# A change to a kernel

A Trainium2 kernel in raw Bass. Each change is traced through the code before it is run; then its result is given, and at the end why.

## The inputs

From the reference program:

~~~python
D_MODEL = 1024
BATCH = 1
SEQ = 512
DEPTH = 1
A_HEADS = 8
A_HEAD_DIM = 64
A_WIDTH = A_HEADS * A_HEAD_DIM
IDX_HEADS = 8
IDX_DIM = 32
TOPK_MAX = 256
DSA_BLOCK = 64
S5_WIDTH = 512
S5_GROUP = 16
S5_GROUPS = S5_WIDTH // S5_GROUP
S5_STATE = 64
DT_MIN = 0.001
DT_MAX = 0.1
GLA_HEADS = 4
GLA_DK = 64
GLA_DV = 128
GLA_QK = GLA_HEADS * GLA_DK
GLA_VW = GLA_HEADS * GLA_DV
GLA_RANK = 16
GLA_TAU = 16.0
GLA_CHUNK = 64
N_BRANCH = 3
BRANCH_WIDTH = 512
D_FF = 2816
CONV_W = 3
EPS = 1e-6
IN_SPLITS = (A_WIDTH, A_WIDTH, A_WIDTH,
             IDX_HEADS * IDX_DIM, IDX_DIM, IDX_HEADS,
             S5_WIDTH,
             GLA_QK, GLA_QK, GLA_VW, GLA_VW,
             GLA_RANK,
             N_BRANCH * D_MODEL)
D_IN = sum(IN_SPLITS)
kernel_name = 'hybrid_gated_dsa_s5_gla_trunk'
~~~

The reference program's inputs, by name, type and shape:

~~~text
x: float32 [1, 512, 1024]
c: float32 [1, 1024]
mix_mod_w: float32 [1, 1024, 3072]
mix_mod_b: float32 [1, 3072]
mix_pre_g: float32 [1, 1024]
mix_post_g: float32 [1, 1024]
w_in: float32 [1, 1024, 6968]
s5_lam_re: float32 [1, 32, 64]
s5_lam_im: float32 [1, 32, 64]
s5_log_dt: float32 [1, 32]
s5_b_re: float32 [1, 32, 64, 16]
s5_b_im: float32 [1, 32, 64, 16]
s5_c_re: float32 [1, 32, 16, 64]
s5_c_im: float32 [1, 32, 16, 64]
s5_d: float32 [1, 512]
s5_w_glu: float32 [1, 512, 1024]
gla_w_gate: float32 [1, 16, 256]
gla_b_gate: float32 [1, 256]
gla_norm_g: float32 [1, 4, 128]
w_branch: float32 [1, 3, 512, 1024]
w_out: float32 [1, 1024, 1024]
ffn_mod_w: float32 [1, 1024, 3072]
ffn_mod_b: float32 [1, 3072]
ffn_pre_g: float32 [1, 1024]
ffn_post_g: float32 [1, 1024]
ffn_w_up: float32 [1, 1024, 5632]
ffn_conv_w: float32 [1, 3, 5632]
ffn_conv_b: float32 [1, 5632]
ffn_w_down: float32 [1, 2816, 1024]
~~~

## The kernel

This version passes the check below. Parts that the changes do not touch are left out, as marked.

~~~python
from contextlib import ExitStack
import math
import concourse.bass as bass
from concourse import mybir
F32 = mybir.dt.float32
F32R = mybir.dt.float32r
U32 = mybir.dt.uint32
ALU = mybir.AluOpType
ACT = mybir.ActivationFunctionType
AX = mybir.AxisListType
P = 128
T = 512
D = 1024
NT = T // P
NK = D // P
HA, DH = 8, 64
HI, DI = 8, 32
TOPK = min(256, T // 4)
BW = 512
NB = BW // P
NBR = 3
SG, SP_, SN = 32, 16, 64
GP = SG // 2
L = P // SP_
NM = T // L
GH, GDK, GDV, GC = 4, 64, 128, 64
NC = T // GC
RANK = 16
TAU = 16.0
FF = 2816
NF = FF // P
EPS = 1e-6
BIG = 1.0e30
TAKEN = -3.4e38
NEVER = -3.3e38
C_AQ, C_AK, C_AV, C_IQ, C_IK, C_IW = 0, 512, 1024, 1536, 1792, 1824
C_U, C_GQ, C_GK, C_GV, C_GR, C_LR, C_GL = 1832, 2344, 2600, 2856, 3368, 3880, 3896
V_MB, V_PRE, V_POST, V_C, V_SD, V_GB, V_GN, V_FMB, V_FPRE, V_FPOST = 0, 24, 32, 40, 48, 52, 54, 58, 82, 90
V_CW, V_CB, V_LR, V_LI, V_N = 98, 230, 274, 290, 306
RING = 3
SW = 256
def count_up(parts):
    at, n = {}, 0
    for name, uses in parts:
        at[name] = n
        n += uses
    return at
SLAB = count_up([("mod", 8), ("iq", 1), ("u", 2), ("q", 2), ("k", 2), ("v", 2), ("modg", 4), ("gq", 1), ("gk", 1),
                 ("gv", 2), ("gr", 2), ("glu", 2), ("merge", 24), ("out", 4), ("up", 22), ("down", 11), ("end", 0)])
PARTS = ((0, 0), (0, 1), (1, 0))
ACC = count_up([("x", NK), ("iq", 2), ("ik", 1), ("lr", 1), ("iw", 1), ("u", 4), ("q", 4), ("k", 4), ("v", 4),
                ("gq", 2), ("gk", 2), ("gv", 4), ("gr", 4), ("glu", 8), ("merge", 48), ("out", 8), ("up", 44),
                ("down", 4), ("xo", 8)])
SIDE = count_up([("vec", 1), ("ctr", 2), ("mod", 1), ("dots", 24), ("w1", 8), ("lag", 2), ("shift", 8), ("state", 4),
                 ("modg", 1), ("y", 4), ("z", 2), ("att", 64), ("ya", 4), ("kt", 2), ("kv", 4), ("gatt", 4),
                 ("o", 4), ("ot", 4), ("fmod", 12), ("down", 3)])
SLOW = count_up([("rms0", 1), ("pv", 4), ("rms1", 1), ("rms2", 1), ("down", 1), ("rms3", 1)])
def s_use(i):
    return SIDE["att"] + max(2 * i - 1, 0)
def pt_use(i):
    return SIDE["att"] + min(2 * i + 2, 2 * NT * HA - 1)
DOWN_ORDER = (7, 0, 1, 2, 3, 4, 5, 6)
class Steps:
    def __init__(self, eng, sem):
        self.eng, self.sem, self.n = eng, sem, 0
    def do(self, ins):
        ins.then_inc(self.sem, 1)
        self.n += 1
    def settle(self):
        self.eng.wait_ge(self.sem, self.n)
def trunk_kernel(nc, x, c, mix_mod_w, mix_mod_b, mix_pre_g, mix_post_g, w_in, s5_lam_re, s5_lam_im, s5_log_dt,
# ... lines 72 to 75 left out
    with ctx:
        def sb(name, shape, dt=F32):
            return ctx.enter_context(nc.sbuf_tensor(name, shape, dt))
        def sem(name):
            return ctx.enter_context(nc.semaphore(name))
        def sems(name, n):
            return [sem(f"{name}{i}") for i in range(n)]
        with ExitStack() as early:
            def region(stack, name, shape, dt=F32):
                return stack.enter_context(nc.sbuf_tensor(name, shape, dt))
# ... lines 86 to 102 left out
        fmod_slab = sb("fmod_slab", [P, NK, SW])
# ... lines 104 to 115 left out
        vT = sb("vT", [P, V_N])
        ident = sb("ident", [P, P])
        wide = sb("wide", [P, (L - 1) * SP_ + P])
        mean = sb("mean", [P, P])
        chunkmask = sb("chunkmask", [P, P])
        csil = sb("csil", [P, NK])
        mod = sb("mod", [P, 24])
        fmod = sb("fmod", [P, 24])
        pre = sb("pre", [P, NK])
        post = sb("post", [P, NK])
# ... lines 126 to 136 left out
        sc = sb("sc", [P, 28, GP])
        gemv = sb("gemv", [P, 2, SW])
        bank = [ctx.enter_context(nc.psum_tensor(f"bank{i}", [P, 512], F32)) for i in range(8)]
        x_keep = nc.dram_tensor("x_keep", (P, NK, T), F32).ap()
        u_dram = nc.dram_tensor("u_dram", (SG, SP_, L, NM), F32).ap()
        y_dram = nc.dram_tensor("y_dram", (SG, SP_, L, NM), F32).ap()
        def tiles(region, n):
            return region.rearrange("p (a t) -> p a t", a=n)
# ... lines 145 to 147 left out
        xtok = a_w1t[:, 0:4096].rearrange("p (a d) -> p a d", a=NT)
        xT = tiles(a_w1, NK)
        sq = tiles(a_wk[:, 0:1024], 2)
        rb = a_wk[:, 1024:1536]
# ... lines 152 to 158 left out
        w1 = a_w1.rearrange("p (c g n) -> p c g n", c=2, g=GP)
# ... lines 160 to 168 left out
        lag = a_s5[:, 2048:2560]
        crow = a_q[:, 0:1024].rearrange("p (c r d n) -> p c r d n", c=2, r=4, d=2)
        gq, gk, cum, e1 = (tiles(a_w1[:, 1024 * i:1024 * i + 1024], 2) for i in range(4))
# ... lines 172 to 176 left out
        gatt = a_tmp.rearrange("p (h t q) -> p h t q", h=GH, t=NT)
# ... lines 178 to 187 left out
        slab_in = sems("slab_in", RING)
        slab_used = sem("slab_used")
# ... lines 190 to 196 left out
        fmod_in = sem("fmod_in")
        gemv_k = sem("gemv_k")
        acc_done = sem("acc_done")
        acc_out = sems("acc_out", 4)
        side_done = sem("side_done")
        side_out = sems("side_out", 3)
# ... lines 203 to 205 left out
        x_in, vec_in, c_in, b_in, dt_in, small_in = (sem(n) for n in (
            "x_in", "vec_in", "c_in", "b_in", "dt_in", "small_in"))
        x_kept, x_back, u_store, ub_in, y_store, y_in, out_st = (sem(n) for n in (
            "x_kept", "x_back", "u_store", "ub_in", "y_store", "y_in", "out_st"))
        consts = sem("consts")
# ... lines 211 to 213 left out
        c_sig, c_silu = sem("c_sig"), sem("c_silu")
        mod_ready, post_ready = sem("mod_ready"), sem("post_ready")
        hx, h_ready = sem("hx"), sem("h_ready")
# ... lines 217 to 234 left out
        def acc(n):
            return bank[n % 4]
        def side(n):
            return bank[4 + n % 3]
        slow = bank[7]
        def acc_read(eng, n):
            eng.wait_ge(acc_done, n + 1)
        def acc_copied(eng, n):
            eng.wait_ge(acc_out[n % 4], n // 4 + 1)
        def side_read(eng, n):
            eng.wait_ge(side_done, n + 1)
        def side_copied(eng, n):
            eng.wait_ge(side_out[n % 3], n // 3 + 1)
        def slow_read(eng, n):
            eng.wait_ge(slow_done, n + 1)
        def slow_copied(eng, n):
            eng.wait_ge(slow_out, n + 1)
        def down_bank(m):
            if m < 4:
                return acc(ACC["down"] + m)
            return side(SIDE["down"] + m - 4) if m < 7 else slow
        def slab_k(s, cols=SW):
            return ring[:, s % RING, :].rearrange("p (k n) -> p k n", n=cols)
        def rows(w):
            return w.rearrange("(k p) n -> p k n", p=P)
        def split_no(s):
            return s - SLAB["merge"]
        block = ctx.enter_context(nc.Block())
        def o_part(b):
            return og[:, 2 * (b // 2):2 * (b // 2) + 2, :].rearrange("p t (h d e) -> p t d h e", h=2, d=2)[:, :, b % 2]
        @block.sync
        def _(sp):
            def load(s, view, src):
                if s >= RING:
                    sp.wait_ge(slab_used, s - RING + 1)
                sp.dma_start(view, src).then_inc(slab_in[s % RING], 16)
            def slabs(name, w, col, n):
                for j in range(n):
                    load(SLAB[name] + j, slab_k(SLAB[name] + j), rows(w[:, col + SW * j:col + SW * j + SW]))
            def half_slabs(name, w, col):
                for j in range(2):
                    load(SLAB[name] + j, slab_k(SLAB[name] + j, BW), rows(w[BW * j:BW * j + BW, col:col + BW]))
            win = w_in[0]
            slabs("mod", mix_mod_w[0], 0, 8)
            slabs("iq", win, C_IQ, 1)
            slabs("u", win, C_U, 2)
            slabs("q", win, C_AQ, 2)
            slabs("k", win, C_AK, 2)
            half_slabs("v", win, C_AV)
            slabs("modg", mix_mod_w[0], 2 * D, 4)
            slabs("gq", win, C_GQ, 1)
            slabs("gk", win, C_GK, 1)
            half_slabs("gv", win, C_GV)
            slabs("gr", win, C_GR, 2)
            for j in range(2):
                load(SLAB["glu"] + j, slab_k(SLAB["glu"] + j, BW), rows(s5_w_glu[0][:, BW * j:BW * j + BW]))
            for n in range(SIDE["o"], SIDE["o"] + 4):
                side_read(sp, n)
            with sp.Fori(1, 3) as it:
                for step in range(6):
                    jj, i = step // NBR, step % NBR
                    for m, (w, kt, col) in enumerate(((win, NK, C_GL + D * i), (w_branch[0, i], NB, 0))):
                        s = SLAB["merge"] + 2 * step + m
                        sp.wait_ge(slab_used, it * 12 + (s - RING + 1 - 12))
                        sp.dma_start(slab_k(s)[:, 0:kt, :], rows(w[:, bass.ds(it * (2 * SW) + (col + SW * (jj - 2)), SW)])
                                     ).then_inc(slab_in[s % RING], 16)
                    sp.wait_ge(gemv_k, it * (6 * NK) + NK * (step - 6 + 1))
                    sp.dma_start(fmod_slab[:, :, :], rows(ffn_mod_w[0][:, bass.ds(it * (6 * SW) + SW * (step - 6), SW)])
                                 ).then_inc(fmod_in, 16)
            slabs("out", w_out[0], 0, 4)
            up = ffn_w_up[0]
            with sp.Fori(0, 3) as it:
                for m in range(6):
                    s, half, pair = SLAB["up"] + m, m % 2, m // 2
                    at = sp.snap(it * (3 * SW) + (FF * half + SW * pair))
                    free = sp.snap(it * 6 + (s - RING + 1))
                    sp.wait_ge(slab_used, free)
                    sp.dma_start(slab_k(s), rows(up[:, bass.ds(at, SW)])).then_inc(slab_in[s % RING], 16)
            for m in range(18, 22):
                s, col = SLAB["up"] + m, FF * (m % 2) + SW * (m // 2)
                load(s, slab_k(s), rows(up[:, col:col + SW]))
            for j in range(NF // 2):
                s = SLAB["down"] + j
                load(s, slab_k(s, D), rows(ffn_w_down[0][2 * P * j:2 * P * j + 2 * P, :]))
            for tt in range(NT):
                for half in range(2):
                    acc_copied(sp, ACC["xo"] + 2 * tt + half)
                sp.dma_start(out[0, P * tt:P * tt + P, :], xo[:, tt, :]).then_inc(out_st, 16)
            sp.wait_ge(out_st, 16 * NT)
        @block.gpsimd
        def _(pool):
            st = Steps(pool, gstep)
            small = rows(w_in[0])
            for half in range(2):
                for cc, w in enumerate((s5_c_re, s5_c_im)):
                    pool.dma_start(crow[:, cc, :, half, :],
                                   w[0].rearrange("(r g) p n -> (g p) r n", r=4)).then_inc(c_in, 16)
            for cc, w in enumerate((s5_b_re, s5_b_im)):
                pool.dma_start(brow[:, cc, :, :], w[0].rearrange("(g d) n p -> (d n) g p", d=2)).then_inc(b_in, 16)
            for at, col, n in ((4 * DI, C_IW, HI), (4 * DI + HI, C_LR, RANK), *((DI * r, C_IK, DI) for r in range(4))):
                pool.dma_start(wsmall[:, :, at:at + n], small[:, :, col:col + n]).then_inc(small_in, 16)
            pool.dma_start(wgate[:, :], gla_w_gate[0]).then_inc(small_in, 16)
            st.do(pool.memset(ident[:, :], 0.0))
            st.do(pool.memset(wide[:, :], 0.0))
            st.do(pool.memset(chunkmask[:, :], 1.0))
            pool.memset(mean[:, :], 1.0 / D).then_inc(consts, 1)
            st.settle()
            for m, width in ((ident, P), (wide, (L - 1) * SP_ + P)):
# ... lines 343 to 348 left out
            for k in range(NK - 4, NK):
                acc_copied(pool, ACC["x"] + k)
            pool.dma_start(x_keep, xT).then_inc(x_kept, 16)
            pool.wait_ge(s5_pow, 1)
            side_copied(pool, SIDE["ctr"])
# ... lines 354 to 411 left out
            cols = vT[:, V_CW:V_CW + 8 * NF].rearrange("p (j h n) -> p j h n", j=4, h=2)
# ... lines 413 to 424 left out
        def _(act):
            st = Steps(act, astep)
            def copy(dst, src, signal, scale=1.0):
                act.activation(dst, src, ACT.Copy, scale=scale).then_inc(signal, 1)
            def acc_copy(n, dst, src=None, scale=1.0):
                acc_read(act, n)
                copy(dst, acc(n)[:, :] if src is None else src, acc_out[n % 4], scale)
            def side_copy(n, dst, src=None, scale=1.0):
                side_read(act, n)
                copy(dst, side(n)[:, :] if src is None else src, side_out[n % 3], scale)
            def squares(k, src, norm, signal):
                if k >= 2:
                    act.wait_ge(sq_used, (NK - 1) * norm + k - 1)
                act.activation(sq[:, k % 2], src, ACT.Square).then_inc(signal, 1)
            def root(name):
                slow_copied(act, SLOW[name])
                act.activation(rb, rb, ACT.Sqrt).then_inc(rms_root, 1)
            act.dma_start(xtok, x[0].rearrange("(a p) d -> p a d", p=P)).then_inc(x_in, 16)
            at = 0
            for v, n in ((mix_mod_b, 24), (mix_pre_g, 8), (mix_post_g, 8), (c, 8), (s5_d, 4), (gla_b_gate, 2),
                         (gla_norm_g, 4), (ffn_mod_b, 24), (ffn_pre_g, 8), (ffn_post_g, 8)):
                src = v[0] if n != 4 or v.shape[-1] != GDV else v[0].rearrange("a b -> (a b)")
                act.dma_start(vrow[at:at + n, 0, :], src.rearrange("(a b) -> a b", b=P)).then_inc(vec_in, 16)
                at += n
            taps_rows = ffn_conv_w[0].rearrange("j (n b) -> (j n) b", b=P)
# ... lines 450 to 455 left out
            log_dt = sc[:, 24:26, :].rearrange("p a g -> p (a g)")
            act.dma_start(log_dt, s5_log_dt[0].partition_broadcast(P)).then_inc(dt_in, 16)
            act.wait_ge(dt_in, 16)
# ... lines 459 to 462 left out
            side_copy(SIDE["vec"], vT[:, :], side(SIDE["vec"])[:, 0:V_N])
            side_copied(act, SIDE["vec"])
            act.activation(csil[:, :], vT[:, V_C:V_C + NK], ACT.Sigmoid).then_inc(c_sig, 1)
# ... lines 466 to 477 left out
            for k in range(NK):
                n = ACC["x"] + k
                acc_read(act, n)
                st.do(act.activation(xT[:, k], acc(n)[:, :], ACT.Copy))
                squares(k, acc(n)[:, :], 0, acc_out[n % 4])
            act.wait_ge(s5_ang, 1)
            act.activation(sc[:, 4, :], sc[:, 2, :], ACT.Exp).then_inc(s5_trig, 1)
            act.wait_ge(s5_ang, 2)
            act.activation(sc[:, 6, :], sc[:, 7, :], ACT.Sin).then_inc(s5_trig, 1)
            act.activation(sc[:, 5, :], sc[:, 3, :], ACT.Sin).then_inc(s5_trig, 1)
            root("rms0")
            act.wait_ge(mod_ready, 1)
            for k in range(NK):
                act.wait_ge(hx, k + 1)
                act.activation(hT[:, k], hT[:, k], ACT.Identity, scale=pre[:, k:k + 1],
                               bias=mod[:, k:k + 1]).then_inc(h_ready, 1)
# ... lines 494 to 586 left out
            def top(s, per=0, it=0, kt=NK):
                act.wait_ge(slab_in[s % RING], it * (16 * per // RING) + 16 * (s // RING + 1))
                if split_no(s) >= 2:
                    act.wait_ge(slab_used, it * per + (s - 1))
                act.activation(w_hi[:, split_no(s) % 2, 0:kt * SW], ring[:, s % RING, 0:kt * SW], ACT.Copy
                               ).then_inc(w_top, 1)
# ... lines 593 to 647 left out
            def ff_top_part(j):
                act.wait_ge(ff_ready, 2 + 2 * j + 2)
                act.activation(ff_hi[:, j % 2], arena[:, 2 * T * j:2 * T * j + 2 * T], ACT.Copy).then_inc(ff_top, 1)
# ... lines 651 to 678 left out
        def _(dve):
            st = Steps(dve, vstep)
            tt_, ts, stt = dve.tensor_tensor, dve.tensor_scalar, dve.scalar_tensor_tensor
            def cmul(out_r, out_i, ar, ai, br, bi, t):
                st.do(tt_(t[0], ar, br, ALU.mult))
                st.do(tt_(t[1], ai, bi, ALU.mult))
                st.do(tt_(t[2], ar, bi, ALU.mult))
                st.do(tt_(t[3], ai, br, ALU.mult))
                st.settle()
                st.do(tt_(out_r, t[0], t[1], ALU.subtract))
                st.do(tt_(out_i, t[2], t[3], ALU.add))
            def inverse_rms(norm, n):
                slow_read(dve, n)
                ts(rb, slow[:, :], EPS, None, ALU.add).then_inc(slow_out, 1)
                dve.wait_ge(rms_root, norm + 1)
                dve.reciprocal(rb, rb).then_inc(rinv, 1)
                dve.wait_ge(rinv, norm + 1)
            S = [sc[:, i, :] for i in range(28)]
            side_copied(dve, SIDE["vec"])
            dve.wait_ge(c_sig, 1)
            tt_(csil[:, :], csil[:, :], vT[:, V_C:V_C + NK], ALU.mult).then_inc(c_silu, 1)
            lr, li = vT[:, V_LR:V_LR + GP], vT[:, V_LI:V_LI + GP]
            dve.wait_ge(dt_exp, 2)
# ... lines 702 to 706 left out
            ROUND = 1.5 * 2.0 ** 23
# ... lines 708 to 760 left out
            inverse_rms(0, SLOW["rms0"])
            for k in range(NK):
                tt_(hT[:, k], xT[:, k], rb, ALU.mult).then_inc(hx, 1)
            dve.wait_ge(x_in, 16)
            acc_copied(dve, ACC["x"] + NK - 1)
            for i in range(L):
# ... lines 767 to 770 left out
            side_read(dve, SIDE["mod"])
            tt_(mod[:, 0:16], side(SIDE["mod"])[:, 0:16], vT[:, V_MB:V_MB + 16], ALU.add
                ).then_inc(side_out[SIDE["mod"] % 3], 1)
            side_copied(dve, SIDE["mod"])
            stt(pre[:, :], mod[:, 8:16], 1.0, vT[:, V_PRE:V_PRE + NK], ALU.add, ALU.mult).then_inc(mod_ready, 1)
# ... lines 776 to 856 left out
            side_read(dve, SIDE["modg"])
            tt_(mod[:, 16:24], side(SIDE["modg"])[:, 0:8], vT[:, V_MB + 16:V_MB + 24], ALU.add
                ).then_inc(side_out[SIDE["modg"] % 3], 1)
            side_copied(dve, SIDE["modg"])
            tt_(post[:, :], mod[:, 16:24], vT[:, V_POST:V_POST + NK], ALU.mult).then_inc(post_ready, 1)
            for a in range(GH):
                n = ACC["gr"] + a
                dve.wait_ge(r_sig, a + 1)
                tt_(sr[:, a], sr[:, a], acc(n)[:, :], ALU.mult).then_inc(acc_out[n % 4], 1)
            for a in range(2):
                n = SIDE["z"] + a
# ... lines 868 to 947 left out
            for b in range(4):
                for i in range(2):
                    v, col = o_part(b)[:, i], 16 + 4 * b + 2 * i
                    tt_(v, v, stat[:, col:col + 2].unsqueeze(2).broadcast_to([P, 2, GDV]), ALU.mult).then_inc(o_norm, 1)
            def rest(s, per=0, it=0, kt=NK):
                dve.wait_ge(w_top, it * per + (split_no(s) + 1))
                tt_(w_lo[:, s % RING, 0:kt * SW], ring[:, s % RING, 0:kt * SW],
                    w_hi[:, split_no(s) % 2, 0:kt * SW].bitcast(F32), ALU.subtract).then_inc(w_ready, 1)
            dve.sem_inc(gemv_k, NK)
            slow_read(dve, SLOW["pv"] + NT - 1)
# ... lines 958 to 970 left out
            def modulate(part, slab, count, it=0, per=0):
                for k in range(NK):
                    if k == 0:
                        ts(part, slab[:, 0, :], csil[:, 0:1], None, ALU.mult).then_inc(gemv_k, 1)
                    else:
                        dve.wait_ge(gemv_k, it * per + (count + k))
                        stt(part, slab[:, k, :], csil[:, k:k + 1], part, ALU.mult, ALU.add).then_inc(gemv_k, 1)
            with dve.Fori(0, 2) as it:
                for step in range(6):
                    jj, i = step // NBR, step % NBR
                    dve.wait_ge(fmod_in, it * 96 + 16 * (step + 1))
                    n = SIDE["fmod"] + step
                    dve.wait_ge(side_out[(n - 2) % 3], it * 2 + ((n - 2) // 3 + 1))
                    modulate(gemv[:, step % 2], fmod_slab, NK * (step + 1), it, 6 * NK)
                    for q in range(2):
                        n = ACC["merge"] + 4 * step + q
                        m = merged[:, bass.ds(it * 4 + (2 * jj + q), 1), :].squeeze(1)
                        dve.wait_ge(acc_done, it * 24 + (n + 3))
                        dve.wait_ge(acc_out[n % 4], it * 6 + (n // 4 + 1))
                        dst = m if i == 0 else mtmp
# ... lines 991 to 1010 left out
            for s in range(SLAB["out"] + 2, SLAB["out"] + 4):
                rest(s)
            for step in range(9, 12):
                side_copied(dve, SIDE["fmod"] + step)
            st.do(tt_(fpost[:, :], fmod[:, 16:24], vT[:, V_FPOST:V_FPOST + NK], ALU.mult))
            stt(fpre[:, :], fmod[:, 8:16], 1.0, vT[:, V_FPRE:V_FPRE + NK], ALU.add, ALU.mult).then_inc(fmod_ready, 1)
            def residual(factor, signal):
                for k in range(NK):
                    st.do(tt_(yT[:, k], yT[:, k], rb, ALU.mult))
                for k in range(NK):
                    dve.wait_ge(vstep, st.n - NK + k + 1)
                    stt(x1[:, k], yT[:, k], factor[:, k:k + 1], x1[:, k], ALU.mult, ALU.add).then_inc(signal, 1)
            inverse_rms(1, SLOW["rms1"])
            dve.wait_ge(x_back, 16)
# ... lines 1025 to 1053 left out
            def ff_rest(j):
                dve.wait_ge(ff_top, j + 1)
                tt_(ff_lo[:, j % 2], arena[:, 2 * T * j:2 * T * j + 2 * T], ff_hi[:, j % 2].bitcast(F32), ALU.subtract
                    ).then_inc(ff_split, 1)
# ... lines 1058 to 1073 left out
        def _(pe):
            def mm(dst, w, moving, start, stop, signal=None, **kw):
                ins = pe.matmul(dst, w, moving, start=start, stop=stop, **kw)
                if signal is not None:
                    ins.then_inc(signal, 1)
            def take(s):
                pe.wait_ge(slab_in[s % RING], 16 * (s // RING + 1))
            def acc_free(n):
                if n >= 4:
                    acc_copied(pe, n - 4)
            def side_free(n):
                if n >= 3:
                    side_copied(pe, n - 3)
            def channel_tile(n, s, q, moving, kt=NK, cols=SW):
                acc_free(n)
                for k in range(kt):
                    mm(acc(n)[:, :], slab_k(s, cols)[:, k, P * q:P * q + P], moving[:, k], k == 0, k == kt - 1,
                       slab_used if k == 0 and q == 0 else acc_done if k == kt - 1 else None)
            def split_tile(n, s, q, moving, kt=NK, used=True, dst=None):
                for k in range(kt):
                    for i, (wp, mp) in enumerate(PARTS):
                        w = (w_hi[:, split_no(s) % 2], w_lo[:, s % RING])[wp].rearrange("p (k n) -> p k n", n=SW)
                        first, last = k == i == 0, k == kt - 1 and i == 2
                        mm(acc(n)[:, :], w[:, k, P * q:P * q + P], moving[mp][:, k], first, last,
                           acc_done if last else slab_used if first and q == 0 else None)
            def project(name, a):
                s = SLAB[name] + a // 2
                if a % 2 == 0:
                    take(s)
                channel_tile(ACC[name] + a, s, a % 2, hT)
            def token_tiles(name):
                for half in range(2):
                    s = SLAB[name] + half
                    take(s)
                    for tt in range(NT):
                        n = ACC[name] + tt
                        if half == 0:
                            acc_free(n)
                        for k in range(4):
                            mm(acc(n)[:, :], hT[:, 4 * half + k, P * tt:P * tt + P], slab_k(s, BW)[:, k, :],
                               half == k == 0, half == 1 and k == 3,
                               slab_used if tt == k == 0 else acc_done if half == 1 and k == 3 else None)
            def modulate(name, slabs, use):
                side_free(use)
                for j in range(slabs):
                    take(SLAB[name] + j)
                    for q in range(2):
                        for k in range(NK):
                            last = j == slabs - 1 and q == 1 and k == NK - 1
                            mm(side(use)[:, 2 * j + q:2 * j + q + 1], slab_k(SLAB[name] + j)[:, k, P * q:P * q + P],
                               csil[:, k:k + 1], k == 0, k == NK - 1,
                               side_done if last else slab_used if q == k == 0 and SLAB[name] + j else None)
            def sum_squares(k, name):
                mm(slow[:, :], mean[:, :], sq[:, k % 2], k == 0, k == NK - 1,
                   slow_done if k == NK - 1 else sq_used)
            def dots(d):
                n, tt, h = SIDE["dots"] + d, 1 + d // HI, d % HI
                part, w = slice(DI * (h % 4), DI * (h % 4) + DI), P * (tt + 1)
                side_free(n)
                mm(side(n)[:, 0:w], iqT[part, h // 4, P * tt:P * tt + P], ikT[part, 0:w], True, True, side_done)
# ... lines 1134 to 1138 left out
            pe.transpose(side(n)[:, V_CW + P:V_N], vrow[0:V_N - V_CW - P, 2, :],
                         ident[0:V_N - V_CW - P, 0:V_N - V_CW - P]).then_inc(side_done, 1)
            pe.wait_ge(c_in, 64)
            for cc in range(2):
                n = SIDE["ctr"] + cc
                for r in range(4):
                    ins = pe.transpose(side(n)[:, P * r:P * r + P],
                                       crow[:, cc, r].rearrange("p d n -> p (d n)"), ident[:, :])
                ins.then_inc(side_done, 1)
            pe.wait_ge(x_in, 16)
            for k in range(NK + 1):
                if k < NK:
                    n = ACC["x"] + k
                    acc_free(n)
                    for tt in range(NT):
                        ins = pe.transpose(acc(n)[:, P * tt:P * tt + P], xtok[:, tt, P * k:P * k + P], ident[:, :])
                    ins.then_inc(acc_done, 1)
                if k:
                    acc_copied(pe, ACC["x"] + k - 1)
                    sum_squares(k - 1, "rms0")
            pe.wait_ge(c_silu, 1)
            modulate("mod", 8, SIDE["mod"])
            pe.wait_ge(h_ready, NK)
            project("iq", 0)
            project("iq", 1)
            pe.wait_ge(small_in, 16 * 7)
            for name, c0, w in (("ik", 0, P), ("lr", 4 * DI + HI, RANK)):
                n = ACC[name]
# ... lines 1167 to 1216 left out
            modulate("modg", 4, SIDE["modg"])
# ... lines 1218 to 1339 left out
            with pe.Fori(0, 2) as it:
                for step in range(6):
                    i, s = step % NBR, SLAB["merge"] + 2 * step
                    for m, moving, kt in ((0, (h_hi, h_lo), NK), (1, (ys_hi[i], ys_lo[:, i]), NB)):
                        pe.wait_ge(w_ready, it * 12 + (split_no(s) + m + 1))
                        for q in range(2):
                            n = ACC["merge"] + 4 * step + 2 * m + q
                            pe.wait_ge(acc_out[n % 4], it * 6 + n // 4)
                            split_tile(n, s + m, q, moving, kt)
                    n = SIDE["fmod"] + step
                    pe.wait_ge(gemv_k, it * (6 * NK) + NK * (step + 2))
                    pe.wait_ge(side_out[n % 3], it * 2 + n // 3)
                    for q in range(2):
                        mm(side(n)[:, q:q + 1], gemv[:, step % 2, P * q:P * q + P], mean[:, 0:1], True, True,
                           side_done if q else None)
# ... lines 1355 to 1367 left out
            for k in range(NK):
# ... lines 1369 to 1373 left out
            def up_pair(it, pair):
                for r in range(4):
                    n, s = ACC["up"] + 4 * pair + r, SLAB["up"] + 2 * pair + r // 2
                    if r % 2 == 0:
                        pe.wait_ge(w_ready, it * 6 + (split_no(s) + 1))
                    pe.wait_ge(acc_out[n % 4], it * 3 + n // 4)
                    split_tile(n, s, r % 2, (h_hi, h_lo))
# ... lines 1381 to 1420 left out
_INS = ['x', 'c', 'mix_mod_w', 'mix_mod_b', 'mix_pre_g', 'mix_post_g', 'w_in', 's5_lam_re', 's5_lam_im', 's5_log_dt', 's5_b_re', 's5_b_im', 's5_c_re', 's5_c_im', 's5_d', 's5_w_glu', 'gla_w_gate', 'gla_b_gate', 'gla_norm_g', 'w_branch', 'w_out', 'ffn_mod_w', 'ffn_mod_b', 'ffn_pre_g', 'ffn_post_g', 'ffn_w_up', 'ffn_conv_w', 'ffn_conv_b', 'ffn_w_down']
_OUTS = [((1, T, D), 'float32')]
def kernel(**inputs):
# ... lines 1424 to 1429 left out
    for name in _INS:
        a = _np.ascontiguousarray(inputs[name])
        arrays[f"in_{name}_dram"] = a
        args.append(nc.dram_tensor(f"in_{name}_dram", a.shape, _mybir.dt.from_np(a.dtype), kind="ExternalInput").ap())
    for i, (shape, dtype) in enumerate(_OUTS):
        dt = _mybir.dt.from_np(_np.dtype(dtype))
        args.append(nc.dram_tensor(f"out_{i}_dram", shape, dt, kind="ExternalOutput").ap())
# ... lines 1437 to 1440 left out
~~~

## The check

Each version is built for the chip and then run in the instruction-level simulator with its race detector on. The run must end, and the outputs must be finite and agree with the reference within bounds. A version can fail by a data race, a semaphore race, a deadlock, NaN or inf, wrong values, a read of memory that it has not written, or a refusal by the build. The simulator fills memory that was never written with NaN and refuses most reads of bytes that still belong to an earlier tile.

## Change 1, to the kernel above

~~~diff
--- before.py
+++ after.py
@@ -45,15 +45,15 @@
         at[name] = n
         n += uses
     return at
-SLAB = count_up([("mod", 8), ("iq", 1), ("u", 2), ("q", 2), ("k", 2), ("v", 2), ("modg", 4), ("gq", 1), ("gk", 1),
+SLAB = count_up([("mod", 8), ("iq", 1), ("u", 2), ("q", 2), ("k", 2), ("v", 2), ("gq", 1), ("gk", 1),
                  ("gv", 2), ("gr", 2), ("glu", 2), ("merge", 24), ("out", 4), ("up", 22), ("down", 11), ("end", 0)])
 PARTS = ((0, 0), (0, 1), (1, 0))
 ACC = count_up([("x", NK), ("iq", 2), ("ik", 1), ("lr", 1), ("iw", 1), ("u", 4), ("q", 4), ("k", 4), ("v", 4),
                 ("gq", 2), ("gk", 2), ("gv", 4), ("gr", 4), ("glu", 8), ("merge", 48), ("out", 8), ("up", 44),
                 ("down", 4), ("xo", 8)])
-SIDE = count_up([("vec", 1), ("ctr", 2), ("mod", 1), ("dots", 24), ("w1", 8), ("lag", 2), ("shift", 8), ("state", 4),
-                 ("modg", 1), ("y", 4), ("z", 2), ("att", 64), ("ya", 4), ("kt", 2), ("kv", 4), ("gatt", 4),
-                 ("o", 4), ("ot", 4), ("fmod", 12), ("down", 3)])
+SIDE = count_up([("vec", 1), ("mod", 1), ("ctr", 2), ("dots", 24), ("w1", 8), ("lag", 2), ("shift", 8), ("state", 4),
+                 ("y", 4), ("z", 2), ("att", 64), ("ya", 4), ("kt", 2), ("kv", 4), ("gatt", 4),
+                 ("o", 4), ("ot", 4), ("fmod", 12), ("modg", 1), ("down", 3)])
 SLOW = count_up([("rms0", 1), ("pv", 4), ("rms1", 1), ("rms2", 1), ("down", 1), ("rms3", 1)])
 def s_use(i):
     return SIDE["att"] + max(2 * i - 1, 0)
@@ -195,7 +195,8 @@
         h2_top, h2_ready = sem("h2_top"), sem("h2_ready")
         ff_top, ff_split = sem("ff_top"), sem("ff_split")
         fmod_in = sem("fmod_in")
-        gemv_k = sem("gemv_k")
+        fmod_used = sem("fmod_used")
+        mod_k, gemv_k = sem("mod_k"), sem("gemv_k")
         acc_done = sem("acc_done")
         acc_out = sems("acc_out", 4)
         side_done = sem("side_done")
@@ -212,7 +213,7 @@
         rms_root, rinv = sem("rms_root"), sem("rinv")
         sq_ready = sem("sq_ready")
         c_sig, c_silu = sem("c_sig"), sem("c_silu")
-        mod_ready, post_ready = sem("mod_ready"), sem("post_ready")
+        mod_ready = sem("mod_ready")
         hx, h_ready = sem("hx"), sem("h_ready")
         dt_exp, s5_ang, s5_trig, s5_pow = sem("dt_exp"), sem("s5_ang"), sem("s5_trig"), sem("s5_pow")
         s5_tables, w2_ready = sem("s5_tables"), sem("w2_ready")
@@ -281,7 +282,6 @@
             slabs("q", win, C_AQ, 2)
             slabs("k", win, C_AK, 2)
             half_slabs("v", win, C_AV)
-            slabs("modg", mix_mod_w[0], 2 * D, 4)
             slabs("gq", win, C_GQ, 1)
             slabs("gk", win, C_GK, 1)
             half_slabs("gv", win, C_GV)
@@ -290,6 +290,7 @@
                 load(SLAB["glu"] + j, slab_k(SLAB["glu"] + j, BW), rows(s5_w_glu[0][:, BW * j:BW * j + BW]))
             for n in range(SIDE["o"], SIDE["o"] + 4):
                 side_read(sp, n)
+            sp.sem_inc(fmod_used, 1)
             with sp.Fori(1, 3) as it:
                 for step in range(6):
                     jj, i = step // NBR, step % NBR
@@ -298,10 +299,14 @@
                         sp.wait_ge(slab_used, it * 12 + (s - RING + 1 - 12))
                         sp.dma_start(slab_k(s)[:, 0:kt, :], rows(w[:, bass.ds(it * (2 * SW) + (col + SW * (jj - 2)), SW)])
                                      ).then_inc(slab_in[s % RING], 16)
-                    sp.wait_ge(gemv_k, it * (6 * NK) + NK * (step - 6 + 1))
+                    sp.wait_ge(fmod_used, it * 6 + (step - 5))
                     sp.dma_start(fmod_slab[:, :, :], rows(ffn_mod_w[0][:, bass.ds(it * (6 * SW) + SW * (step - 6), SW)])
                                  ).then_inc(fmod_in, 16)
             slabs("out", w_out[0], 0, 4)
+            for j in range(4):
+                sp.wait_ge(fmod_used, 12 + j + 1)
+                sp.dma_start(fmod_slab[:, :, :], rows(mix_mod_w[0][:, 2 * D + SW * j:2 * D + SW * j + SW])
+                             ).then_inc(fmod_in, 16)
             up = ffn_w_up[0]
             with sp.Fori(0, 3) as it:
                 for m in range(6):
@@ -324,6 +329,18 @@
         @block.gpsimd
         def _(pool):
             st = Steps(pool, gstep)
+            st.do(pool.memset(ident[:, :], 0.0))
+            st.do(pool.memset(wide[:, :], 0.0))
+            st.do(pool.memset(chunkmask[:, :], 1.0))
+            pool.memset(mean[:, :], 1.0 / D).then_inc(consts, 1)
+            st.settle()
+            for m, width in ((ident, P), (wide, (L - 1) * SP_ + P)):
+                pool.affine_select(out=m[:, :], in_=m[:, :], compare_op=ALU.not_equal, fill=1.0, base=0,
+                                   pattern=[[-1, width]], channel_multiplier=1).then_inc(consts, 1)
+            st.do(pool.affine_select(out=chunkmask[:, :], in_=chunkmask[:, :], compare_op=ALU.is_ge, fill=0.0,
+                                     base=0, pattern=[[1, P]], channel_multiplier=-1))
+            st.settle()
+            pool.memset(chunkmask[0:GC, GC:P], 0.0).then_inc(consts, 1)
             small = rows(w_in[0])
             for half in range(2):
                 for cc, w in enumerate((s5_c_re, s5_c_im)):
@@ -334,18 +351,6 @@
             for at, col, n in ((4 * DI, C_IW, HI), (4 * DI + HI, C_LR, RANK), *((DI * r, C_IK, DI) for r in range(4))):
                 pool.dma_start(wsmall[:, :, at:at + n], small[:, :, col:col + n]).then_inc(small_in, 16)
             pool.dma_start(wgate[:, :], gla_w_gate[0]).then_inc(small_in, 16)
-            st.do(pool.memset(ident[:, :], 0.0))
-            st.do(pool.memset(wide[:, :], 0.0))
-            st.do(pool.memset(chunkmask[:, :], 1.0))
-            pool.memset(mean[:, :], 1.0 / D).then_inc(consts, 1)
-            st.settle()
-            for m, width in ((ident, P), (wide, (L - 1) * SP_ + P)):
-                pool.affine_select(out=m[:, :], in_=m[:, :], compare_op=ALU.not_equal, fill=1.0, base=0,
-                                   pattern=[[-1, width]], channel_multiplier=1).then_inc(consts, 1)
-            st.do(pool.affine_select(out=chunkmask[:, :], in_=chunkmask[:, :], compare_op=ALU.is_ge, fill=0.0,
-                                     base=0, pattern=[[1, P]], channel_multiplier=-1))
-            st.settle()
-            pool.memset(chunkmask[0:GC, GC:P], 0.0).then_inc(consts, 1)
             for k in range(NK - 4, NK):
                 acc_copied(pool, ACC["x"] + k)
             pool.dma_start(x_keep, xT).then_inc(x_kept, 16)
@@ -439,7 +444,6 @@
             def root(name):
                 slow_copied(act, SLOW[name])
                 act.activation(rb, rb, ACT.Sqrt).then_inc(rms_root, 1)
-            act.dma_start(xtok, x[0].rearrange("(a p) d -> p a d", p=P)).then_inc(x_in, 16)
             at = 0
             for v, n in ((mix_mod_b, 24), (mix_pre_g, 8), (mix_post_g, 8), (c, 8), (s5_d, 4), (gla_b_gate, 2),
                          (gla_norm_g, 4), (ffn_mod_b, 24), (ffn_pre_g, 8), (ffn_post_g, 8)):
@@ -453,16 +457,28 @@
             for i, v in enumerate((s5_lam_re, s5_lam_im)):
                 act.dma_start(vrow[48 + 16 * i:64 + 16 * i, 2, :],
                               v[0].rearrange("(g d) n -> g (d n)", d=2)).then_inc(vec_in, 16)
+            act.dma_start(xtok, x[0].rearrange("(a p) d -> p a d", p=P)).then_inc(x_in, 16)
             log_dt = sc[:, 24:26, :].rearrange("p a g -> p (a g)")
             act.dma_start(log_dt, s5_log_dt[0].partition_broadcast(P)).then_inc(dt_in, 16)
+            side_copy(SIDE["vec"], vT[:, :], side(SIDE["vec"])[:, 0:V_N])
+            side_copied(act, SIDE["vec"])
+            act.activation(csil[:, :], vT[:, V_C:V_C + NK], ACT.Sigmoid).then_inc(c_sig, 1)
             act.wait_ge(dt_in, 16)
             for d in range(2):
                 part = slice(SN * d, SN * d + SN)
                 act.activation(sc[part, 1, :], log_dt[part].rearrange("p (g d) -> p d g", d=2)[:, d, :], ACT.Exp
                                ).then_inc(dt_exp, 1)
-            side_copy(SIDE["vec"], vT[:, :], side(SIDE["vec"])[:, 0:V_N])
-            side_copied(act, SIDE["vec"])
-            act.activation(csil[:, :], vT[:, V_C:V_C + NK], ACT.Sigmoid).then_inc(c_sig, 1)
+            for k in range(NK):
+                n = ACC["x"] + k
+                acc_read(act, n)
+                st.do(act.activation(xT[:, k], acc(n)[:, :], ACT.Copy))
+                squares(k, acc(n)[:, :], 0, acc_out[n % 4])
+            root("rms0")
+            act.wait_ge(mod_ready, 1)
+            for k in range(NK):
+                act.wait_ge(hx, k + 1)
+                act.activation(hT[:, k], hT[:, k], ACT.Identity, scale=pre[:, k:k + 1],
+                               bias=mod[:, k:k + 1]).then_inc(h_ready, 1)
             for cc in range(2):
                 n = SIDE["ctr"] + cc
                 side_read(act, n)
@@ -475,22 +491,11 @@
                         copy(cT[part, cc], src, side_out[n % 3])
                     else:
                         st.do(act.activation(cT[part, cc], src, ACT.Copy))
-            for k in range(NK):
-                n = ACC["x"] + k
-                acc_read(act, n)
-                st.do(act.activation(xT[:, k], acc(n)[:, :], ACT.Copy))
-                squares(k, acc(n)[:, :], 0, acc_out[n % 4])
             act.wait_ge(s5_ang, 1)
             act.activation(sc[:, 4, :], sc[:, 2, :], ACT.Exp).then_inc(s5_trig, 1)
             act.wait_ge(s5_ang, 2)
             act.activation(sc[:, 6, :], sc[:, 7, :], ACT.Sin).then_inc(s5_trig, 1)
             act.activation(sc[:, 5, :], sc[:, 3, :], ACT.Sin).then_inc(s5_trig, 1)
-            root("rms0")
-            act.wait_ge(mod_ready, 1)
-            for k in range(NK):
-                act.wait_ge(hx, k + 1)
-                act.activation(hT[:, k], hT[:, k], ACT.Identity, scale=pre[:, k:k + 1],
-                               bias=mod[:, k:k + 1]).then_inc(h_ready, 1)
             for a in range(2):
                 acc_copy(ACC["iq"] + a, iqT[:, a])
             acc_copy(ACC["ik"], ikT)
@@ -693,10 +698,32 @@
                 dve.wait_ge(rms_root, norm + 1)
                 dve.reciprocal(rb, rb).then_inc(rinv, 1)
                 dve.wait_ge(rinv, norm + 1)
-            S = [sc[:, i, :] for i in range(28)]
+            def modulate(part, slab, count, signal, it=0, per=0):
+                for k in range(NK):
+                    if k == 0:
+                        ts(part, slab[:, 0, :], csil[:, 0:1], None, ALU.mult).then_inc(signal, 1)
+                    else:
+                        dve.wait_ge(signal, it * per + (count + k))
+                        stt(part, slab[:, k, :], csil[:, k:k + 1], part, ALU.mult, ALU.add).then_inc(signal, 1)
             side_copied(dve, SIDE["vec"])
             dve.wait_ge(c_sig, 1)
             tt_(csil[:, :], csil[:, :], vT[:, V_C:V_C + NK], ALU.mult).then_inc(c_silu, 1)
+            dve.wait_ge(c_silu, 1)
+            for j in range(8):
+                s = SLAB["mod"] + j
+                dve.wait_ge(slab_in[s % RING], 16 * (s // RING + 1))
+                if j >= 2:
+                    dve.wait_ge(slab_used, s - 1)
+                modulate(gemv[:, j % 2], slab_k(s), NK * j, mod_k)
+            inverse_rms(0, SLOW["rms0"])
+            for k in range(NK):
+                tt_(hT[:, k], xT[:, k], rb, ALU.mult).then_inc(hx, 1)
+            side_read(dve, SIDE["mod"])
+            stt(mod[:, 0:16], side(SIDE["mod"])[:, 0:16], float(D), vT[:, V_MB:V_MB + 16], ALU.mult, ALU.add
+                ).then_inc(side_out[SIDE["mod"] % 3], 1)
+            side_copied(dve, SIDE["mod"])
+            stt(pre[:, :], mod[:, 8:16], 1.0, vT[:, V_PRE:V_PRE + NK], ALU.add, ALU.mult).then_inc(mod_ready, 1)
+            S = [sc[:, i, :] for i in range(28)]
             lr, li = vT[:, V_LR:V_LR + GP], vT[:, V_LI:V_LI + GP]
             dve.wait_ge(dt_exp, 2)
             tt_(S[2], lr, S[1], ALU.mult).then_inc(s5_ang, 1)
@@ -758,9 +785,6 @@
             t = [a_tmp[:, 256 * i:256 * i + 256].rearrange("p (g q) -> p g q", g=GP) for i in range(4)]
             cmul(bb[:, 0], bb[:, 1], *f, brow[:, 0], brow[:, 1], t)
             st.settle()
-            inverse_rms(0, SLOW["rms0"])
-            for k in range(NK):
-                tt_(hT[:, k], xT[:, k], rb, ALU.mult).then_inc(hx, 1)
             dve.wait_ge(x_in, 16)
             acc_copied(dve, ACC["x"] + NK - 1)
             for i in range(L):
@@ -768,11 +792,6 @@
                     "p (g q) -> p g q", g=GP) for n in range(4)]
                 a = [p[:, :, L - 1 - i:L - i].broadcast_to([P, GP, SP_]) for p in (apr, api)]
                 cmul(w1T[:, 0, :, i, :], w1T[:, 1, :, i, :], *a, bb[:, 0], bb[:, 1], t)
-            side_read(dve, SIDE["mod"])
-            tt_(mod[:, 0:16], side(SIDE["mod"])[:, 0:16], vT[:, V_MB:V_MB + 16], ALU.add
-                ).then_inc(side_out[SIDE["mod"] % 3], 1)
-            side_copied(dve, SIDE["mod"])
-            stt(pre[:, :], mod[:, 8:16], 1.0, vT[:, V_PRE:V_PRE + NK], ALU.add, ALU.mult).then_inc(mod_ready, 1)
             mag, pc, ps = S[17], S[18], S[19]
             st.do(tt_(mag, S[4], S[4], ALU.mult))
             src = (S[6], S[5])
@@ -854,11 +873,6 @@
                 cmul(xst[:, 0, g, 1:], xst[:, 1, g, 1:], zst[:, 0, g], zst[:, 1, g], ph[:, 0, g], ph[:, 1, g], t)
                 st.settle()
             dve.memset(xst[:, :, :, 0:1], 0.0).then_inc(state_ready, 1)
-            side_read(dve, SIDE["modg"])
-            tt_(mod[:, 16:24], side(SIDE["modg"])[:, 0:8], vT[:, V_MB + 16:V_MB + 24], ALU.add
-                ).then_inc(side_out[SIDE["modg"] % 3], 1)
-            side_copied(dve, SIDE["modg"])
-            tt_(post[:, :], mod[:, 16:24], vT[:, V_POST:V_POST + NK], ALU.mult).then_inc(post_ready, 1)
             for a in range(GH):
                 n = ACC["gr"] + a
                 dve.wait_ge(r_sig, a + 1)
@@ -953,7 +967,6 @@
                 dve.wait_ge(w_top, it * per + (split_no(s) + 1))
                 tt_(w_lo[:, s % RING, 0:kt * SW], ring[:, s % RING, 0:kt * SW],
                     w_hi[:, split_no(s) % 2, 0:kt * SW].bitcast(F32), ALU.subtract).then_inc(w_ready, 1)
-            dve.sem_inc(gemv_k, NK)
             slow_read(dve, SLOW["pv"] + NT - 1)
             for h in range(GH):
                 n = SIDE["ot"] + h
@@ -968,20 +981,13 @@
             for h in range(GH):
                 dve.wait_ge(y2_top, h + 1)
                 tt_(ys_lo[:, 2, h], ys[:, 2, h], ys_hi2[:, h].bitcast(F32), ALU.subtract).then_inc(y2_ready, 1)
-            def modulate(part, slab, count, it=0, per=0):
-                for k in range(NK):
-                    if k == 0:
-                        ts(part, slab[:, 0, :], csil[:, 0:1], None, ALU.mult).then_inc(gemv_k, 1)
-                    else:
-                        dve.wait_ge(gemv_k, it * per + (count + k))
-                        stt(part, slab[:, k, :], csil[:, k:k + 1], part, ALU.mult, ALU.add).then_inc(gemv_k, 1)
             with dve.Fori(0, 2) as it:
                 for step in range(6):
                     jj, i = step // NBR, step % NBR
                     dve.wait_ge(fmod_in, it * 96 + 16 * (step + 1))
                     n = SIDE["fmod"] + step
                     dve.wait_ge(side_out[(n - 2) % 3], it * 2 + ((n - 2) // 3 + 1))
-                    modulate(gemv[:, step % 2], fmod_slab, NK * (step + 1), it, 6 * NK)
+                    modulate(gemv[:, step % 2], fmod_slab, NK * step, gemv_k, it, 6 * NK)
                     for q in range(2):
                         n = ACC["merge"] + 4 * step + q
                         m = merged[:, bass.ds(it * 4 + (2 * jj + q), 1), :].squeeze(1)
@@ -1008,8 +1014,16 @@
             s = SLAB["out"] + 1
             tt_(w_lo[:, s % RING, NB * SW:], ring[:, s % RING, NB * SW:], w_hi[:, 1, NB * SW:].bitcast(F32), ALU.subtract
                 ).then_inc(half_ready, 1)
-            for s in range(SLAB["out"] + 2, SLAB["out"] + 4):
-                rest(s)
+            rest(SLAB["out"] + 2)
+            for j in range(4):
+                dve.wait_ge(fmod_in, 16 * (12 + j + 1))
+                if j < 2:
+                    side_copied(dve, SIDE["fmod"] + 10 + j)
+                else:
+                    dve.wait_ge(fmod_used, 12 + j)
+                modulate(gemv[:, j % 2], fmod_slab, NK * (12 + j), gemv_k)
+                if j == 1:
+                    rest(SLAB["out"] + 3)
             for step in range(9, 12):
                 side_copied(dve, SIDE["fmod"] + step)
             st.do(tt_(fpost[:, :], fmod[:, 16:24], vT[:, V_FPOST:V_FPOST + NK], ALU.mult))
@@ -1020,6 +1034,11 @@
                 for k in range(NK):
                     dve.wait_ge(vstep, st.n - NK + k + 1)
                     stt(x1[:, k], yT[:, k], factor[:, k:k + 1], x1[:, k], ALU.mult, ALU.add).then_inc(signal, 1)
+            side_read(dve, SIDE["modg"])
+            st.do(stt(mod[:, 16:24], side(SIDE["modg"])[:, 0:8], float(D), vT[:, V_MB + 16:V_MB + 24], ALU.mult, ALU.add))
+            st.settle()
+            tt_(post[:, :], mod[:, 16:24], vT[:, V_POST:V_POST + NK], ALU.mult).then_inc(side_out[SIDE["modg"] % 3], 1)
+            side_copied(dve, SIDE["modg"])
             inverse_rms(1, SLOW["rms1"])
             dve.wait_ge(x_back, 16)
             residual(post, x1_ready)
@@ -1088,7 +1107,7 @@
                 acc_free(n)
                 for k in range(kt):
                     mm(acc(n)[:, :], slab_k(s, cols)[:, k, P * q:P * q + P], moving[:, k], k == 0, k == kt - 1,
-                       slab_used if k == 0 and q == 0 else acc_done if k == kt - 1 else None)
+                       slab_used if k == 0 and q == 0 and s != SLAB["iq"] else acc_done if k == kt - 1 else None)
             def split_tile(n, s, q, moving, kt=NK, used=True, dst=None):
                 for k in range(kt):
                     for i, (wp, mp) in enumerate(PARTS):
@@ -1113,16 +1132,10 @@
                             mm(acc(n)[:, :], hT[:, 4 * half + k, P * tt:P * tt + P], slab_k(s, BW)[:, k, :],
                                half == k == 0, half == 1 and k == 3,
                                slab_used if tt == k == 0 else acc_done if half == 1 and k == 3 else None)
-            def modulate(name, slabs, use):
-                side_free(use)
-                for j in range(slabs):
-                    take(SLAB[name] + j)
-                    for q in range(2):
-                        for k in range(NK):
-                            last = j == slabs - 1 and q == 1 and k == NK - 1
-                            mm(side(use)[:, 2 * j + q:2 * j + q + 1], slab_k(SLAB[name] + j)[:, k, P * q:P * q + P],
-                               csil[:, k:k + 1], k == 0, k == NK - 1,
-                               side_done if last else slab_used if q == k == 0 and SLAB[name] + j else None)
+            def modulate(use, j, part, first, last):
+                for q in range(2):
+                    mm(side(use)[:, 2 * j + q:2 * j + q + 1], part[:, P * q:P * q + P], mean[:, 0:1], True, True,
+                       side_done if last and q else None if q else first)
             def sum_squares(k, name):
                 mm(slow[:, :], mean[:, :], sq[:, k % 2], k == 0, k == NK - 1,
                    slow_done if k == NK - 1 else sq_used)
@@ -1138,13 +1151,7 @@
             pe.transpose(side(n)[:, V_CW:V_CW + P], vrow[:, 1, :], ident[:, :])
             pe.transpose(side(n)[:, V_CW + P:V_N], vrow[0:V_N - V_CW - P, 2, :],
                          ident[0:V_N - V_CW - P, 0:V_N - V_CW - P]).then_inc(side_done, 1)
-            pe.wait_ge(c_in, 64)
-            for cc in range(2):
-                n = SIDE["ctr"] + cc
-                for r in range(4):
-                    ins = pe.transpose(side(n)[:, P * r:P * r + P],
-                                       crow[:, cc, r].rearrange("p d n -> p (d n)"), ident[:, :])
-                ins.then_inc(side_done, 1)
+            side_free(SIDE["mod"])
             pe.wait_ge(x_in, 16)
             for k in range(NK + 1):
                 if k < NK:
@@ -1156,8 +1163,17 @@
                 if k:
                     acc_copied(pe, ACC["x"] + k - 1)
                     sum_squares(k - 1, "rms0")
-            pe.wait_ge(c_silu, 1)
-            modulate("mod", 8, SIDE["mod"])
+                j = k - 1
+                if j >= 0:
+                    pe.wait_ge(mod_k, NK * (j + 1))
+                    modulate(SIDE["mod"], j, gemv[:, j % 2], slab_used, j == 7)
+            pe.wait_ge(c_in, 64)
+            for cc in range(2):
+                n = SIDE["ctr"] + cc
+                for r in range(4):
+                    ins = pe.transpose(side(n)[:, P * r:P * r + P],
+                                       crow[:, cc, r].rearrange("p d n -> p (d n)"), ident[:, :])
+                ins.then_inc(side_done, 1)
             pe.wait_ge(h_ready, NK)
             project("iq", 0)
             project("iq", 1)
@@ -1214,7 +1230,6 @@
                         col = NM * (g // 2 % 8)
                         mm(side(n)[part, col:col + NM], w1[:, cc, g // 2, part], ub[:, g], True, True,
                            side_done if g == 16 * hf + 15 else None)
-            modulate("modg", 4, SIDE["modg"])
             project("gq", 0)
             project("gq", 1)
             project("gk", 0)
@@ -1347,11 +1362,11 @@
                             pe.wait_ge(acc_out[n % 4], it * 6 + n // 4)
                             split_tile(n, s + m, q, moving, kt)
                     n = SIDE["fmod"] + step
-                    pe.wait_ge(gemv_k, it * (6 * NK) + NK * (step + 2))
+                    pe.wait_ge(gemv_k, it * (6 * NK) + NK * (step + 1))
                     pe.wait_ge(side_out[n % 3], it * 2 + n // 3)
                     for q in range(2):
                         mm(side(n)[:, q:q + 1], gemv[:, step % 2, P * q:P * q + P], mean[:, 0:1], True, True,
-                           side_done if q else None)
+                           side_done if q else fmod_used)
             pe.wait_ge(m_split, 2 * NK)
             for k in range(NK + 1):
                 if k < NK:
@@ -1365,6 +1380,12 @@
                 if k:
                     acc_copied(pe, ACC["out"] + k - 1)
                     sum_squares(k - 1, "rms1")
+                if k % 2:
+                    j = k // 2
+                    if j == 0:
+                        side_free(SIDE["modg"])
+                    pe.wait_ge(gemv_k, NK * (12 + j + 1))
+                    modulate(SIDE["modg"], j, gemv[:, j % 2], fmod_used, j == 3)
             for k in range(NK):
                 pe.wait_ge(sq_ready, k + 1)
                 if k == 0:
~~~

### Trace

1. The hunks in order.
 - Counts: SLAB loses modg (later slabs move down by 4). SIDE puts mod at 1 and ctr at 2–3; modg moves to just before down.
 - New semaphores fmod_used and mod_k; post_ready goes.
 - SP: modg slab loads go, `sp.sem_inc(fmod_used, 1)` is added, the fmod_slab loads wait on fmod_used, and four more fmod_slab loads follow the out slabs.
 - Pool: the constants are built before its DMAs.
 - ACT: the xtok DMA moves later, the vec copy earlier; x copies, rms0 and hT come before ctr.
 - DVE: `modulate` takes a signal and runs on the 8 mod slabs early; mod uses float(D). Late modg loop on fmod_slab, with `rest` calls interleaved; post is computed before rms1.
 - PE: `channel_tile` skips slab_used for iq. New `modulate` reduces gemv against mean, interleaved in the x loop and the out loop. ctr transposes move after the x loop.

2. Slab numbers. mod is 0–7, iq 8, u 9–10, merge 25. In the old scheme the first matmul of slab s, the second glu slab apart, brings slab_used to s. Now mod j brings it to j+1, so 8 after j=7; iq adds nothing; u's first matmul gives 9. From iq on, the value equals s again. Loads: slab 3 waits for 1 (mod 0's reduction, which follows mod_k 8, so slab 0 has been read); slab 10 waits for 8 (mod 7); slab 11 waits for 9, by which time iq's matmuls have completed in program order. The ring is sound.

3. Side numbers. vec 0 (bank 4), mod 1 (bank 5), ctr 2 (bank 6) and 3 (bank 4), dots from 4. ctr+1 overwrites vec's bank without a side_free. Does a line order it? PE has waited for mod_k 64 by then, and DVE's first modulate follows `side_copied(dve, SIDE["vec"])`. Ordered. side_out[0] counts vec 1, ctr+1 2, and dots n=6 waits for 2. y is now 50, fmod 142, modg 154 and down 155, the latter as before. The fmod waits are formed from n, and 6 steps are 2 uses per bank, so `it * 2` holds. modg uses bank 5; its side_out[1] increment comes from post's tt_, and down+2 (157) waits for that count.

4. fmod_used. SP adds 1; PE adds one per step at q=0. SP's first wait, it=1, step 0, is 1; step 1 waits for 2, which needs PE's step 0. After 12 steps it stands at 13. The late load j=0 waits for 13, j=1 for 14 (modg reduction 0). The slab has been read by DVE before each, since PE waited for gemv_k. gemv_k without the head start: DVE counts from NK*step, PE waits for NK*(step+1). These agree.

5. New operands. `stt` takes one PSUM tensor, an fp32 immediate and an SBUF tensor: legal. The matmul takes gemv columns as weights and mean[:, 0:1], giving [128,1]; the sum is divided by D, and float(D) restores it. csil is guarded by `dve.wait_ge(c_silu, 1)`. Values hold.

6. gemv reuse in the early loop. DVE: `if j >= 2: dve.wait_ge(slab_used, s - 1)`, then `modulate(gemv[:, j % 2], ...)`, whose first `ts` overwrites all 256 columns. PE: `for q in range(2): mm(..., part[:, P * q:P * q + P], ..., side_done if last and q else None if q else first)`. So q=0 carries slab_used and q=1 carries nothing, except the last. Trip j=2: the wait is for slab_used >= 1, met by completion of modulate 0's q=0, which read gemv[:, 0, 0:128]. The q=1 matmul, which reads gemv[:, 0, 128:256], comes after it in PE order. Does anything else order that read before DVE's write?

7. Testing that. DVE's other waits are slab_in[2] >= 16, a load with no wait at all for s=2, and its own mod_k. j=3 waits for 2, which is q=0 of reduction 1; slab 3's load waits for slab_used 1 only. j=7 waits for 6, q=0 of reduction 5. The Trainium skill's TensorE page says that matmuls start and complete in program order: q=0 ending says nothing about the later q=1 having read its weights. In the old scheme value s-1 came from the first matmul of slab s-1, which put all of slab s-2 behind it; in the mod loop the same value now comes from slab s-2 itself. The read of columns 128–255 and the `ts` write are unordered on every trip from j=2.

8. The modg loop. j=0 and 1 wait for side_copied of fmod 10 and 11, which follow side_done at q=1: closed. j=2 waits for fmod_used >= 14: 13 plus reduction 0's q=0. Again q=1 of reduction 0 is not covered; j=3 waits for 15, the same gap.

9. Could the modg interleave also stall? PE at k=1 waits for gemv_k >= 104. DVE reaches it after `rest(SLAB["out"] + 2)`, which needs w_top 27. `top(s)` for out+2 waits for slab_used >= out+1, given by slab out+1's first matmul. If tile k uses slab out+k//2, that is k=2, behind PE's wait at k=1: a cycle. By contrast rest(out+3), after j=1, needs k=4, which follows k=3, and fits. The out loop's tile lines and ACT's out calls are left out, so this stays likely rather than shown.

10. Removed and moved waits. post_ready has no remaining printed user; post is read by DVE after `side_copied(dve, SIDE["modg"])`, which its own tt_ signals. hT and rb are now written before the S5 work; their region aliases are left out. The early x loop has no cycle: mod j's load needs reduction j-3, DVE's j needs j-2, and PE's reduction j needs only DVE's j. rms0 follows the eight modulates on DVE, while PE's sums proceed meanwhile.

11. Weighing. The gemv overwrite is visible in printed lines, occurs at the start of the run, and is unordered on any schedule. The possible stall in the out loop lies much later and rests partly on unseen lines. The forecast is a data race on gemv between PE's q=1 weight read and DVE's next write, with a hang as the second candidate.

Verdict before the run: it fails with a data race (chance of passing: 9 in 100).

### Result

The version failed with a data race.

~~~text
RaceCondition: Single-core race (core 0)
WRITE(gemv) without proper synchronization with prior op READ(gemv) which is PE instruction #14, but this WRITE is only synchronized with PE instructions through #13.
Prior Instruction I-3617 :  PE Matmult out=[dt.float32@bank5_set+1:[[512, 128], [1, 1]]] in=[dt.float32@mean_set:[[128, 128], [1, 1]], dt.float32@gemv_set+128:[[512, 128], [1, 128]]] start_tensor_calc=True stop_tensor_calc=True tile_size=(128, 128) tile_position=(0, 0) 
Current Instruction I-1676 : DVE TensorScalarPtr wait:S[slab_used]>=1 out=[dt.float32@gemv_set:[[512, 128], [1, 256]]] in=[dt.float32@ring_set+4096:[[6144, 128], [1, 256]], dt.float32@csil_set:[[8, 128], [1, 1]]] op0=AluOpType.mult reverse0=False op1=AluOpType.bypass reverse1=False apply_transpose=False is_tensor_scalar_addr=False is_scalar_tensor_tensor=False is_tensor_tensor_scan=False negate_second_output=False  update:S[mod_k]++1
~~~

## Trying a fix

Steps 6 to 8 found this fault. PE #14, I-3617, is reduction 0's q=1 read at gemv+128; DVE I-1676 overwrites gemv on `slab_used` >= 1, reaching only #13. The shared `modulate` must signal on q=1, covering `mod` and `modg`. The patch also delays step 9's reductions past the likely hang.

~~~diff
--- before.py
+++ after.py
@@ -1136,5 +1136,5 @@
                 for q in range(2):
                     mm(side(use)[:, 2 * j + q:2 * j + q + 1], part[:, P * q:P * q + P], mean[:, 0:1], True, True,
-                       side_done if last and q else None if q else first)
+                       side_done if last and q else first if q or last else None)
             def sum_squares(k, name):
                 mm(slow[:, :], mean[:, :], sq[:, k % 2], k == 0, k == NK - 1,
@@ -1381,6 +1381,6 @@
                     acc_copied(pe, ACC["out"] + k - 1)
                     sum_squares(k - 1, "rms1")
-                if k % 2:
-                    j = k // 2
+                if k >= 5:
+                    j = k - 5
                     if j == 0:
                         side_free(SIDE["modg"])
~~~

Each non-last reduction signals after both reads, and the last keeps one increment on q=0, so the counts stand. With reductions at k=5 to 8, the load of slab out+3 and rest(out+2) need only k=2, likely slab out+1's first matmul, and rest(out+3) needs k=4 and reduction 0, both before tile 6. The moved norm and S5 work may still collide through left-out region aliases; that is the main risk. Chance of passing: 70 in 100.

The patched version deadlocked.

~~~text
DeadlockException: Deadlock detected!
simulate(): machine quiescent with 29 timeline(s) still parked — deadlock:
  Core 0: ACT waits for SP, SP waits for PE, PE waits for ACT.
  The program has branches, so an instruction said to be still to come may never run.
  Core 0: ACT is stuck at I-1272 (EventSemaphore, just before kernel.py:596): slab_in2 (Sem102) is 272 and must be >= 288. SP I-291 (DMACopy, kernel.py:317) would add 16, but comes 5 instructions after I-276, where SP is stuck; 6 more instructions would add to it.
  Core 0: SP is stuck at I-276 (DMACopy, kernel.py:308): fmod_used (Sem118) is 15 and must be >= 16. PE I-5709 (Matmult, kernel.py:1095) would add 1, but comes 2 instructions after I-5706, where PE is stuck; 1 more instruction would add to it.
  Core 0: PE is stuck at I-5706 (Matmult, kernel.py:1095): acc_out3 (Sem125) is 25 and must be >= 26. ACT I-1277 (Act
~~~

### A second try, on top of the first

The run got beyond the gemv race; the first patch fell short by moving `modg` reductions too late. `fmod_used` is 15: 1 from SP, 12 steps, reductions 0 and 1. SP waits for 16, reduction 2, before the load of j=3; its `up` loads come after. ACT needs slab_in2 288, 16 * 18, slab 53, which is SLAB["up"]. PE needs acc_out3 26, the copy of use 103, out+6, before reduction 2 at k=7. The cut message names ACT I-1277, after I-1272, as the likely increment. Reduction 2 must therefore precede the k=7 wait. Step 9's cycle still bars reduction 0 from k=1. Placing the four at k=3 to 6 meets both bounds; moving SP's loads instead would take more lines.

~~~diff
--- before.py
+++ after.py
@@ -1381,6 +1381,6 @@
                     acc_copied(pe, ACC["out"] + k - 1)
                     sum_squares(k - 1, "rms1")
-                if k >= 5:
-                    j = k - 5
+                if 3 <= k <= 6:
+                    j = k - 3
                     if j == 0:
                         side_free(SIDE["modg"])
~~~

By k=3 the loads and rest(out+2) can proceed. Reduction 0 frees j=1's load; rest(out+3) needs k=4, so j=2 can finish by k=5. Reduction 2 then frees SP for j=3 and `up` before PE waits on out+6. Reduction 3 at k=6 needs no later tile. Signals and totals stay unchanged. Likely remaining risk: ACT's left-out order around out+3 and out+4, or a later aliasing fault. Chance of passing: 83 in 100.

The patched version passed the check.

The run confirms that the race and the first try's hang are gone; the patched version was not run on a chip. It cures the `gemv` fault. It gives up the `modg` reductions' spread over k=1 to 7; no run tested the k=1 placement with the race cured, and the try rested that bar on left-out out-loop lines. In the first cause, "Steps 6 to 8" and "covering `mod` and `modg`" are too wide; steps 6 and 7 found the fault, and it lies in the `mod` loop alone: `fmod_in` 16 * 15 and 16 * 16 already ordered the late reuse.

## Why change 1 failed

A count on q=0 does not cover q=1. The rule comes from the code and the message: the TensorE page's program order only carries completion backwards, from a later matmul to earlier ones. Before the change the mod matmuls read `csil` and the ring slabs directly, so no `gemv` half was reused there.

The hang came with the first patch's placement. SP issues in order, so a late `fmod_slab` load waiting for a reduction also holds back the `up` loads behind it. A reduction that frees such a load has to come before any PE wait that depends on those later loads.

A chip would be exposed to the race too: the engines run unsynchronised, so DVE may overwrite weights that q=1 has yet to load. How often that happens was not measured.

The trace in hindsight. The forecast was right. Steps 6 and 7 decided it.

Step 8 is false in calling the late loop open. It looked only at the waits for 14 and 15, but DVE's j=2 also waits for `fmod_in` 16 * 15, which is the third late load. SP issues that load only at `fmod_used` 15, from q=0 of reduction 1, which completes after q=1 of reduction 0. The load for j=3 waits for 16 and covers q=1 of reduction 1 in the same way. The single `fmod_slab` thus closes there what the ring of three slabs leaves open in the early loop.

Step 9 suspected a stall at k=1. It missed a second path: the late loads follow `slabs("out", w_out[0], 0, 4)`, and the load of out+3 waits for `slab_used` out+1, likely given at k=2. The deadlock after the first try lay at k=7 and came from that try's own placement, so it does not settle step 9.

Step 10 left the region aliases open; they lie in left-out lines, and the passing run met no fault from them.

To carry over. When a buffer is read by several matmuls and one increment releases it for overwriting, check that the increment sits on the last of those reads or on work ordered after it, or that another wait orders that read before the overwrite, especially where a helper's signal moves from guarding one buffer to guarding another. When work that frees a load is moved later, check also what the loads queued behind it feed.
